# A change to a kernel

A Trainium2 kernel in Tile. Each change is traced through the code before it is run; then its result is given, and at the end why.

## The inputs

From the reference program:

~~~python
D_MODEL = 1024
BATCH = 1
SEQ = 512
DEPTH = 1
N_MIXERS = 4
QBLOCK = 128
NORM_EPS = 1e-6
NEG_BIG = -1e30
F32 = jnp.float32
DA_HEADS = 8
DA_HEAD_DIM = 64
DA_IN_WIDTH = 3 * DA_HEADS * 2 * DA_HEAD_DIM
NSA_HEADS = 16
NSA_KV_GROUPS = 2
NSA_HEAD_DIM = 64
NSA_QBLOCK = 64
CMP_BLOCK = 32
CMP_STRIDE = 16
CMP_HIDDEN = 256
SEL_BLOCK = 64
N_SELECT = 8
WINDOW = 512
NSA_IN_WIDTH = NSA_HEADS * NSA_HEAD_DIM + 6 * NSA_KV_GROUPS * NSA_HEAD_DIM + 3 * NSA_HEADS
GDN_HEADS = 8
GDN_HEAD_DIM = 128
GDN_CHUNK = 64
GDN_IN_WIDTH = 4 * GDN_HEADS * GDN_HEAD_DIM + 2 * GDN_HEADS
CONV_WIDTH = 4
LRU_WIDTH = D_MODEL
LRU_BLOCKS = 4
LRU_C = 8.0
N_GROUPS = 4
EXPERTS_PER_GROUP = 4
N_EXPERTS = N_GROUPS * EXPERTS_PER_GROUP
TOP_K_IN_GROUP = 2
D_EXPERT = 512
CTX_LEN = 256
GRID_W = 64
F_WIDTH = D_MODEL // 2
F_GROUPS = 4
F_GROUP_DIM = F_WIDTH // F_GROUPS
HEAD_DIM = 64
NA_WIDTH = D_MODEL - F_WIDTH
NA_HEADS = NA_WIDTH // HEAD_DIM
MIX_WIDTH = F_WIDTH + NA_WIDTH
WIN_ROWS_MAX = 8
def setup_inputs(seed=0):
    out = dict(first_inputs(seed))
    for name, value in second_inputs(seed + 1).items():
        if name != "x":
            out[name + "_2"] = value
    return out
def setup_inputs(seed=0):
    import zlib
    import numpy as np
    out = dict(_drawn_inputs(seed))
    spreads = {}
    factors = {'norm_ffn': 2.993,
     'da_q_norm': 4.668,
     'da_k_norm': 3.983,
     'da_lambda_q1': 2.874,
     'da_lambda_k2': 7.724,
     'da_subln': 3.412,
     'moe_b_group': 4.564,
     'moe_b_router': 8.0,
     'ctx_2': 2.855,
     'norm_g_2': 7.559,
     'b_ada_2': 3.702,
     'q_norm_g_2': 8.0,
     'k_norm_g_2': 8.0,
     'rel_bias_2': 40.174}
    for name, (base, spread) in spreads.items():
        noise = np.random.default_rng([zlib.crc32(name.encode()), seed]).standard_normal(out[name].shape)
        drawn = base * np.exp(spread * noise) if base else spread * noise
        out[name] = jnp.asarray(drawn.astype(out[name].dtype))
    for name, factor in factors.items():
        out[name] = (out[name] * factor).astype(out[name].dtype)
    return out
~~~

## The kernel

This version passes the check below. Parts that the changes do not touch are left out, as marked.

~~~python
import math
from contextlib import ExitStack
import numpy as np
import concourse.bass as bass
import concourse.tile as tile
from concourse import mybir
from concourse._compat import with_exitstack
F16 = mybir.dt.float16
F32 = mybir.dt.float32
I32 = mybir.dt.int32
AF = mybir.ActivationFunctionType
ALU = mybir.AluOpType
AX = mybir.AxisListType
PSUM = bass.MemoryType.PSUM
DRAM = bass.MemoryType.DRAM
P = 128
T = 512
D = 1024
NT = 4
KD = 8
EPS = 1e-6
NEG = -1e30
SW = 256.0
NE = 16
CAP = 96
NHALF = 257
def _table(items):
    t, n = {}, 0
    for name, w in items:
        t[name] = (n, n + w)
        n += w
    return t, n
COLS, NSMALL = _table((("qg", 1), ("kg", 1), ("subln", 1), ("g2", 8), ("cx", 8), ("cc", 8),
                       ("bada", 24), ("lam", 256), ("rb", 20), ("wr", 160), ("gffn", 8)))
CC, NCST = _table((("ident", 128), ("tri", 128), ("iota", CAP), ("lt4", 16), ("rc", 20), ("e96", NE), ("sel", 2),
                   ("hs", 8), ("gqs", 8), ("gks", 8)))
MASTER0 = 256.0
def _consts():
    c = np.zeros((P, NCST), np.float32)
    def put(name, a):
        c[:, CC[name][0]:CC[name][1]] = np.broadcast_to(np.asarray(a, np.float32), (P, CC[name][1] - CC[name][0]))
# ... lines 42 to 50 left out
        cs = np.clip(qc - 8, 0, 48)
# ... lines 52 to 57 left out
    put("rc", np.concatenate([3.0 - np.arange(4), np.tile(1.0 - np.arange(4), 4)]))
# ... lines 59 to 68 left out
    cs = np.concatenate([np.cos(ang), -np.sin(ang[:, :256])], 1)
    cs = cs.reshape(2, P, 513).transpose(1, 0, 2).reshape(P, 1026)
# ... lines 71 to 77 left out
def _window(rel):
    q = np.arange(P)
    k = np.arange(256)
    dr = k[None, :] % 8 - q[:, None] % 8 + 7
    dc = np.clip(k[None, :] // 8 - 8 - q[:, None] // 8, -15, 15) + 15
    return rel[:, dr, dc].transpose(1, 0, 2).reshape(P, 8 * 256)
@with_exitstack
def block_kernel(ctx: ExitStack, tc: tile.TileContext, a, out, dbg=None):
    nc = tc.nc
    const = ctx.enter_context(tc.tile_pool(name="const", bufs=1))
    big = ctx.enter_context(tc.tile_pool(name="big", bufs=1))
    wk = ctx.enter_context(tc.tile_pool(name="wk", bufs=1))
    tiny = ctx.enter_context(tc.tile_pool(name="tiny", bufs=3))
    psm = ctx.enter_context(tc.tile_pool(name="psm", bufs=3, space=PSUM))
    pst = ctx.enter_context(tc.tile_pool(name="pst", bufs=2, space=PSUM))
    pss = ctx.enter_context(tc.tile_pool(name="pss", bufs=3, space=PSUM))
    dram = ctx.enter_context(tc.tile_pool(name="dram", bufs=1, space=DRAM))
    def bank(kind, name):
        return {"mm": psm, "tp": pst, "sc": pss}[kind].tile([P, 512], F32, tag=kind, name=name)
    def slot(name, dt=F32):
        t = big.tile([P, 2048], F32, tag="slot", bufs=18, name=name)
        return t if dt == F32 else t.bitcast(dt)
    class View:
        def __init__(self, parts):
            self.parts, self.n = parts, parts[0].shape[1]
        def __getitem__(self, idx):
            k = idx[1]
            if isinstance(k, slice):
                assert (k.stop - 1) // self.n == k.start // self.n
                i = k.start // self.n
                return self.parts[i][(idx[0], slice(k.start - i * self.n, k.stop - i * self.n)) + idx[2:]]
            return self.parts[k // self.n][(idx[0], k % self.n) + idx[2:]]
    def rows(name, n=NT):
        return View([slot(f"{name}{i}").rearrange("p (t d) -> p t d", t=2) for i in range(n // 2)])
    def hl_slots(name):
        ts = [slot(f"{name}{i}", F16).rearrange("p (v k t) -> p v k t", v=2, k=4) for i in range(2)]
        return ts, View([t[:, 0] for t in ts]), View([t[:, 1] for t in ts])
    def w4(name, dt=F32):
        t = wk.tile([P, D], F32, tag="w4", bufs=5, name=name)
        return t if dt == F32 else t.bitcast(dt)
    def w2(name):
        return wk.tile([P, 512], F32, tag="w2", bufs=6, name=name)
    def sqt(name):
        return wk.tile([P, 512], F32, tag="sq", bufs=2, name=name)
    def h15(name):
        return wk.tile([P, 768], F16, tag="h15", bufs=5, name=name)
    def mm(o, lhsT, rhs, start, stop):
        nc.tensor.matmul(o, lhsT=lhsT, rhs=rhs, start=start, stop=stop)
    def mm3(o, lh, ll, rh, rl, first, last):
        mm(o, lh, rh, first, False)
        mm(o, lh, rl, False, False)
        mm(o, ll, rh, False, last)
    def stt(o, in0, sc, in1, op0=ALU.mult, op1=ALU.add):
        return nc.vector.scalar_tensor_tensor(o, in0, sc, in1, op0=op0, op1=op1)
    def hilo(h, l, src, scale=1.0):
        nc.scalar.activation(h, src, AF.Copy, scale=scale)
        if isinstance(scale, float) and scale == 1.0:
            return nc.vector.tensor_tensor(l, src, h, op=ALU.subtract)
        return stt(l, src, scale, h, op1=ALU.subtract)
    x_in = rows("x_in")
    cst = const.tile([P, NCST], F32, name="cst")
    gmixB = w4("gmixB")
    sm = const.tile([P, NSMALL], F32, name="sm")
    def S(name, i=0, n=1):
        lo = COLS[name][0]
        return sm[:, lo + i:lo + i + n]
    def K(name, i=0, n=None):
        lo, hi = CC[name]
        return cst[:, lo + i:(hi if n is None else lo + i + n)]
    ident = K("ident")
    mhalf = const.tile([P, 8], F32, name="mhalf")
    nc.gpsimd.memset(mhalf, -0.5)
    def load(src, name, parts=1, q=None, between=()):
        n = 2048 // src.shape[2]
        ts = [slot(f"{name}{i}") for i in range(-(-src.shape[1] // n))]
        step = max(n // parts, 1)
        for i in range(0, src.shape[1], step):
            w = min(step, src.shape[1] - i)
            o = ts[i // n][:, i % n * src.shape[2]:(i % n + w) * src.shape[2]].rearrange("p (k n) -> p k n", k=w)
            (q or nc.sync).dma_start(o, src[:, i:i + w])
            if i // step < len(between):
                between[i // step]()
        return ts
    def cols(w, c):
        return w[:, c * 512:(c + 1) * 512].rearrange("(k p) n -> p k n", p=P)
    def rsqrt(ss, n, mult, eps, name):
        u = tiny.tile([P, n], F32, tag=f"rs{n}", name=name + "u")
        nc.vector.tensor_scalar(u, ss, mult, eps, op0=ALU.mult, op1=ALU.add)
        r = tiny.tile([P, n], F32, tag=f"rr{n}", name=name + "r")
        nc.gpsimd.tensor_tensor(r, u, mhalf[:, :n], op=ALU.pow)
        return r
    def row_squares(src, name):
        ss = tiny.tile([P, 1], F32, tag="ss", name=name + "ss")
        junk = sqt(name + "j").bitcast(F16)
        nc.scalar.activation(junk, src, AF.Square, accum_out=ss)
        return ss
    def row_rstd(src, name, scale=1.0):
        ss = row_squares(src, name)
        return rsqrt(ss, 1, 1.0 / (D * scale * scale), EPS / (scale * scale), name)
    def transpose_to(o, in_, n=P):
        nc.tensor.transpose(o, in_, ident[:n, :n])
    def flip_half(src, h, l, t, nm, scale, g):
        pt = bank("tp", f"{nm}{t}{g}")
        for k in range(4):
            transpose_to(pt[:, k * P:(k + 1) * P], src[:, (g * 4 + k) * P:(g * 4 + k + 1) * P])
        o = (slice(None), slice(g * 4, g * 4 + 4), slice(t * P, (t + 1) * P))
        hilo(h[o], l[o], pt.rearrange("p (k t) -> p k t", k=4), scale)
    def flip_rows(src, h, l, t, nm, scale):
        for g in range(2):
            flip_half(src, h, l, t, nm, scale, g)
    class Fill:
        def __init__(self, gen, total):
            self.gen, self.total, self.done, self.live = gen, total, 0, True
        def step(self, n=1):
            for _ in range(n):
                if self.live:
                    try:
                        next(self.gen)
                        self.done += 1
                    except StopIteration:
                        self.live = False
        def upto(self, frac):
            while self.live and self.done < frac * self.total:
                self.step()
        def drain(self):
            while self.live:
                self.step()
    def run_all(*gens):
        for g in gens:
            for _ in g:
                pass
    class Weights:
        def __init__(self, src, name, scale=SW, parts=1, q=None, between=(), pool=()):
            self.r = load(src, name, parts, q, between)
            self.s = []
            self.name, self.scale, self.pool, self.i = name, scale, pool, 0
            self.pieces = 2 * len(self.r)
        def piece(self, n=1):
            for _ in range(n):
                if self.i == self.pieces:
                    return
                f, c = self.i // 2, slice(self.i % 2 * 1024, self.i % 2 * 1024 + 1024)
                if len(self.s) == f:
                    self.s.append(slot(f"{self.name}s{f}", F16).rearrange("p (v n) -> p v n", v=2))
                h, l, r = self.s[f][:, 0, c], self.s[f][:, 1, c], self.r[f][:, c]
                if self.i in self.pool:
                    nc.scalar.activation(r, r, AF.Copy, scale=self.scale)
                    nc.scalar.activation(h, r, AF.Copy)
                    nc.gpsimd.tensor_tensor(l, r, h, op=ALU.subtract)
                else:
                    hilo(h, l, r, self.scale)
                self.i += 1
        @property
        def w(self):
            self.piece(self.pieces)
            return [View([t[:, v].rearrange("p (k n) -> p k n", n=512) for t in self.s]) for v in range(2)]
    DQ = 1.0 / (64.0 * SW)
    def heads_norm(ps, o, name, desc):
        sq = sqt(name + "sq")
        nc.scalar.activation(sq, ps, AF.Square)
        ss = tiny.tile([P, 8], F32, tag="ss8", name=name + "ss8")
        nc.vector.reduce_sum(ss, sq.rearrange("p (h d) -> p h d", d=64), axis=AX.X)
        r = rsqrt(ss, 8, 1.0 / 64, EPS / (desc * desc), name)
        return lambda: nc.vector.tensor_tensor(o.rearrange("p (h d) -> p h d", d=64), ps.rearrange("p (h d) -> p h d", d=64),
                                               r[:, :, None].to_broadcast([P, 8, 64]), op=ALU.mult)
    def pairs_T(nats, gain, th, tl, name):
        n = len(nats) * P
        for j in range(4):
            pt = bank("tp", f"{name}p{j}")
            for t, nat in enumerate(nats):
                transpose_to(pt[:, t * P:(t + 1) * P], nat[:, j * P:(j + 1) * P])
            hilo(th[:, j, :n], tl[:, j, :n], pt[:, :n], gain(j))
            yield
    def project(ah, al, t, w, name, kk=range(KD), every=KD, dense=False, then=()):
        ps = bank("sc" if dense and (t + dense) % 2 == 0 else "mm", name)
        s = slice(t * P, (t + 1) * P)
        for i, k in enumerate(kk):
            mm3(ps, ah[:, k, s], al[:, k, s], w[0][:, k, :], w[1][:, k, :], k == kk[0], k == kk[-1])
            if i % every == every - 1 and k != kk[-1]:
                yield
                while then:
                    then.pop()()
        return ps
    def turn(norm, nat, s, o, row=None):
        def go():
            norm()
            if row is not None:
                v = nat.rearrange("p (h d) -> p h d", d=64)
                nc.vector.tensor_tensor(v, v, row[:, None, :].to_broadcast([P, 8, 64]), op=ALU.mult)
            hilo(s[:, :512], s[:, 512:], nat, 64.0 if row is None else 1.0)
            nc.sync.dma_start_transpose(o, s)
        return go
    def proj_heads(ah, al, n, w, gain, th, tl, desc, nm, nxt, every, late, done=None, dense=False, pop=1, turned=None, row=None):
        nats = []
        scale = []
# ... lines 273 to 291 left out
    def proj_plain(ah, al, n, w, evac, nm, nxt, every, late, dense=False):
        for t in range(n):
            ps = yield from project(ah, al, t, w.w, f"{nm}{t}", every=every, dense=dense)
            if t == 0 and late:
                yield from late.pop()
            evac(t, ps)
            if nxt:
                nxt.piece(-(-4 // n))
            yield
    _, hTh, hTl = hl_slots("hT")
    W = {}
    start = ExitStack()
    start.enter_context(tc.manual_schedule())
    def load_x(t):
        nc.sync.dma_start(x_in[:, t, :], a["x"][t * P:(t + 1) * P, :])
# ... lines 307 to 314 left out
    def x_scale(t):
        rs0[t] = row_rstd(x_in[:, t, :], f"n{t}")
    def x_norm(t):
        stt(x_in[:, t, :], x_in[:, t, :], rs0[t], gmixB, op1=ALU.mult)
    def x_flip(t, g):
        flip_half(x_in[:, t, :], hTh, hTl, t, "hp", 64.0, g)
    def q0_part(t, p):
        if p == 0:
            q0ps[t] = bank("sc" if t == 3 else "mm", f"q0{t}")
        w = W["q0"].s[p // 2].rearrange("p v (k n) -> p v k n", n=512)
        ts = slice(t * P, (t + 1) * P)
        for k in (2 * p, 2 * p + 1):
            mm3(q0ps[t], hTh[:, k, ts], hTl[:, k, ts], w[:, 0, k % 4, :], w[:, 1, k % 4, :], k == 0, k == KD - 1)
    def x_half(t):
        x_flip(t, 0)
        x_flip(t, 1)
# ... lines 331 to 359 left out
    lp = const.tile([P, 2], F32, name="lp")
# ... lines 361 to 364 left out
    csil = const.tile([P, KD, 32], F32, name="csil")
# ... lines 366 to 368 left out
    le = const.tile([P, 2], F32, name="le")
    nc.scalar.activation(le, lp, AF.Exp)
    lam = const.tile([P, 1], F32, name="lam")
    lt = const.tile([P, 1], F32, name="lt")
    nc.vector.tensor_sub(lt, le[:, 0:1], le[:, 1:2])
    nc.vector.tensor_scalar(lam, lt, 0.2, -1.0, op0=ALU.add, op1=ALU.mult)
    gq = const.tile([P, 8], F32, name="gq")
    gk = const.tile([P, 8], F32, name="gk")
# ... lines 377 to 380 left out
    wog = const.tile([P, 1], F32, name="wog")
    nc.vector.tensor_scalar_mul(wog, S("subln"), 0.8 * SW)
    tri = const.tile([P, P], F16, name="tri")
    nc.vector.tensor_copy(tri, K("tri"))
    ones = const.tile([P, P], F16, name="ones")
    nc.gpsimd.memset(ones, 1.0)
    misc = const.tile([P, 1152], F32, tag="misc", name="misc_a")
# ... lines 388 to 393 left out
    QK = [None, None]
# ... lines 395 to 408 left out
        def evac(t, ps):
            hilo(vh[:, t, :], vl[:, t, :], ps, 1.0 / SW)
        yield from proj_plain(hTh, hTl, NT, W[f"v{hf}"], evac, f"v{hf}", nxt, every, late, not hf)
    def qkslot(hf):
        QK[hf] = [slot(f"{x}k{hf}", F16).rearrange("p (v j t) -> p v j t", v=2, j=4) for x in "qk"]
    def attention(hf, fill, last=None):
        qh, ql, kh, kl = (x[:, v] for x in QK[hf] for v in range(2))
        vh, vl = vx[hf][:, 0], vx[hf][:, 1]
        steps = [(h, i) for h in range(4) for i in range(NT)]
# ... lines 418 to 420 left out
        def scores(h, i):
            n = P * (i + 1)
            nm = f"{hf * 4 + h}{i}"
            pscs = [bank("sc", f"s{nm}{c}") for c in range(2)]
            for step in range(3):
                for c in range(2):
                    r = slice(c * 64, c * 64 + 64)
                    A = (qh, qh, ql)[step]
                    B = (kh, kl, kh)[step]
                    mm(pscs[c][:, :n], A[r, h, i * P:(i + 1) * P], B[r, h, :n], step == 0, step == 2)
            st[h, i] = pscs
        def soft1(h, i):
# ... lines 433 to 436 left out
            if i == 0:
                sums_h[h] = tiny.tile([P, 2, 4], F32, tag="sums", name="sums" + nm)
            sums = sums_h[h]
            pex = []
            for c, ps in enumerate(st[h, i]):
                z = w2(f"z{nm}{c}")
                mx = tiny.tile([P, 1], F32, tag="mx", name=f"mx{nm}{c}")
# ... lines 444 to 448 left out
        def soft2(h, i):
            n = P * (i + 1)
            nm = f"{hf * 4 + h}{i}"
            pex, sums = st[h, i], sums_h[h]
            rho = tiny.tile([P, 1], F32, tag="rho", name="rho" + nm)
            nc.vector.reciprocal(rho, sums[:, 1, i:i + 1])
            nc.vector.tensor_scalar(rho, rho, sums[:, 0, i:i + 1], lam, op0=ALU.mult, op1=ALU.mult)
            stt(pex[0][:, :n], pex[1][:, :n], rho, pex[0][:, :n])
            st[h, i] = pex[0]
        def flip(h, i):
            n = P * (i + 1)
            nm = f"{hf * 4 + h}{i}"
            pd = st[h, i]
            pt = bank("tp", "pt" + nm)
            for b in range(i + 1):
                transpose_to(pt[:, b * P:(b + 1) * P], pd[:, b * P:(b + 1) * P])
            pth, ptl = h15("pth" + nm), h15("ptl" + nm)
            hilo(pth[:, :n], ptl[:, :n], pt[:, :n], 256.0)
            st[h, i] = (pth, ptl)
        def values(h, i):
            if i == 0:
                pos[h] = bank("mm", f"o{hf * 4 + h}")
            pth, ptl = st.pop((h, i))
            hs = slice(h * P, (h + 1) * P)
            for b in range(i + 1):
                bs = slice(b * P, (b + 1) * P)
                mm3(pos[h][:, i * P:(i + 1) * P], pth[:, bs], ptl[:, bs], vh[:, b, hs], vl[:, b, hs], b == 0, b == i)
        def norm_o(h):
# ... lines 477 to 480 left out
            ss = tiny.tile([P, 4], F32, tag="oss", name=f"oss{head}")
            nc.vector.reduce_sum(ss, sq.rearrange("p (h d) -> p h d", d=P), axis=AX.X)
            ep = tiny.tile([P, 4], F32, tag="oep", name=f"oep{head}")
# ... lines 484 to 488 left out
        def scale_o(h):
            head = hf * 4 + h
            po, r = pos[h]
            on = w2(f"on{head}")
            nc.vector.tensor_tensor(on.rearrange("p (h d) -> p h d", d=P), po.rearrange("p (h d) -> p h d", d=P),
                                    r[:, :, None].to_broadcast([P, 4, P]), op=ALU.mult)
            pos[h] = on
        def flip_o(h):
            head = hf * 4 + h
            on = pos.pop(h)
            pt = bank("tp", f"ot{head}")
            for i in range(NT):
                transpose_to(pt[:, i * P:(i + 1) * P], on[:, i * P:(i + 1) * P])
            hilo(oTh[:, head, :].rearrange("p (c r) -> p c r", r=8), oTl[:, head, :].rearrange("p (c r) -> p c r", r=8),
                 pt.rearrange("p (r c) -> p c r", r=8))
# ... lines 504 to 526 left out
    mod = const.tile([P, 24, 2], F32, name="mod")
    aff = const.tile([P, 2, KD], F32, name="aff")
# ... lines 529 to 531 left out
        ps = bank("sc", f"adap{n}")
# ... lines 533 to 545 left out
    def modulated():
        ada = {n: modulation(n) for n in range(4)}
        order = (2, 3, 0, 1)
        for n in order[:2]:
            next(ada[n])
        for i in range(4):
            yield from ada[order[i]]
            if i + 2 < 4:
                next(ada[order[i + 2]])
            if i == 3:
                for v in range(2):
                    stt(aff[:, v, :], mod[:, 8:16, v], 1.0, S("g2", 0, 8), op0=ALU.add, op1=ALU.mult)
# ... lines 558 to 564 left out
    def both():
        for i, _ in enumerate(proj_qkv(1, 2, None)):
            if i % 4 == 0:
                side.step()
            yield
# ... lines 570 to 572 left out
    XP = rows("XP")
    yps = {}
    def out_part(t, c, half, kk):
        if kk[0] == 0:
            yps[t, c] = bank("sc" if half and c else "mm", f"y{half}{t}{c}")
        s = slice(t * P, (t + 1) * P)
        wh, wl = ws[half].w
        for k in kk:
            mm3(yps[t, c], oTh[:, half * 4 + k, s], oTl[:, half * 4 + k, s], wh[:, 2 * k + c, :], wl[:, 2 * k + c, :], k == 0, k == 3)
    def out_add(t, c):
        cs = slice(c * 512, (c + 1) * 512)
        stt(XP[:, t, cs], yps[t, c], 1.0 / (64.0 * SW), XP[:, t, cs])
    def out_rows(t, c, half):
        out_part(t, c, half, [0, 1])
        if half == 0:
            yield
        out_part(t, c, half, [2, 3])
        out_add(t, c)
        yield
    def spread(col, o, nm):
        for c in range(2):
            ps = bank("mm", f"{nm}{c}")
            for q in range(4):
                mm(ps[:, q * P:(q + 1) * P], col(c * 4 + q).to_broadcast([P, P]), ident, True, True)
            nc.scalar.activation(o[:, c * 512:(c + 1) * 512], ps, AF.Copy)
            yield
    def wout(i):
        return Weights(a["da_w_out"][i * 512:(i + 1) * 512].rearrange("(k p) n -> p k n", p=P), f"wo{i}", wog)
    EW = []
    POOLED = {(0, 0): range(4), (0, 1): (0, 1), (0, 2): (3,)}
    def ahead(limit, q=None):
        while len(EW) < 3 * NE and sum(w.i < w.pieces for w in EW) < limit:
            e, j = divmod(len(EW), 3)
            nm = ("w_gate", "w_up", "w_down")[j]
            EW.append(Weights(a[nm][e].rearrange("(k p) n -> p k n", p=P), f"{nm}{e}", q=q, pool=POOLED.get((e, j), ())))
    def behind():
        xp = a["x"].rearrange("(r c) d -> c r d", r=8)
        for t in range(NT):
            nc.sync.dma_start(XP[:, t, :], xp[16 * t:16 * t + 16])
        ws.append(wout(1))
        for i in range(8):
            yield from out_rows(i // 2, i % 2, 0)
            if i >= 4:
                ws[1].piece(1)
    ws.append(wout(0))
    ws[0].piece(4)
    def split(i, n=1):
        for i in range(i, i + n):
            EW[i // 4].piece()
    def early(i):
        if i == 0:
            ahead(3)
        split((0, 2, 4)[i], (2, 2, 1)[i])
        if i < 2:
            out_part(i, 0, 1, [0, 1, 2])
            out_part(i, 1, 1, [0, 1, 2])
        else:
            out_part(2, 1, 1, [0, 1, 2])
    def behind1():
        for i, _ in enumerate(behind()):
            if i % 1 == 0:
                side.step()
            yield
        side.drain()
    attention(1, Fill(behind1(), 16), early)
    gates = {n: View([t.rearrange("p (k n) -> p k n", k=4) for t in load(cols(a["w_ada"], n), f"ada{n}")]) for n in (4, 5)}
    gp, gr, gm = {}, {}, {}
    def gates_mm(n):
        gp[n] = bank("sc", f"adap{n}")
        for k in range(KD):
            j = k % 4
            mm(gp[n][32 * j:32 * j + 32, :], csil[:, k, :], gates[n][:, k, :], k < 4, k >= 4)
    def gates_rows(n):
        gr[n] = sqt(f"ar{n}")
        nc.scalar.activation(gr[n], gp[n], AF.Copy)
    def gates_cols(n):
        gm[n] = bank("sc", f"modp{n}")
        for q in range(4):
            mm(gm[n][:, q * 2:q * 2 + 2], gr[n][:, q * P:(q + 1) * P], K("sel"), True, True)
    def gates_add(n):
        nc.vector.tensor_tensor(mod[:, n * 4:n * 4 + 4, :], gm[n][:, :8].rearrange("p (n v) -> p n v", v=2),
                                S("bada", n * 4, 4)[:, :, None].to_broadcast([P, 4, 2]), op=ALU.add)
    gainB = w4("gainB")
    nc.gpsimd.dma_start(gainB, a["norm_ffn"].partition_broadcast(P))
    XSh = const.tile([P, NT * D], F16, tag="late", name="XSh").rearrange("p (t d) -> p t d", t=NT)
    XS = [[XSh[:, t, :], w2(f"XSl{t}").bitcast(F16)] for t in range(NT)]
    y_d = dram.tile([NE * CAP, D], F32, name="y_d")
    x1_d = dram.tile([T, D], F32, name="x1_d")
    gx_d = dram.tile([1, D], F32, name="gx_d")
    x2_d = dram.tile([T, D], F32, name="x2_d")
    lgp = bank("mm", "lgp")
    xTs = {}
    rs = {}
    def row_norm(t):
        nc.scalar.dma_start(x1_d[t * P:(t + 1) * P, :], XP[:, t, :])
        rs[t] = row_rstd(XP[:, t, :], f"m{t}", 64.0)
    xg = {}
    def gained(t):
        xg[t] = w4(f"xs{t}")
        nc.vector.tensor_tensor(xg[t], XP[:, t, :], gainB, op=ALU.mult)
    def split_rows(t):
        nc.scalar.activation(XS[t][0], xg[t], AF.Copy, scale=rs[t])
        stt(XS[t][1], xg[t], rs[t], XS[t][0], op1=ALU.subtract)
    def scaled_rows(t):
        xs = w4(f"xs{t}")
        stt(xs, XP[:, t, :], rs[t], gainB, op1=ALU.mult)
        nc.scalar.activation(XS[t][0], xs, AF.Copy)
        nc.gpsimd.tensor_tensor(XS[t][1], xs, XS[t][0], op=ALU.subtract)
    def flip_x(t, g):
        if g == 0:
            xTs[t] = w4(f"xT{t}").rearrange("p (k t) -> p k t", k=KD)
        pt = bank("tp", f"xTp{t}{g}")
        for k in range(4):
            transpose_to(pt[:, k * P:(k + 1) * P], XP[:, t, (g * 4 + k) * P:(g * 4 + k + 1) * P])
        o, i = xTs[t][:, g * 4:g * 4 + 4, :], pt.rearrange("p (k t) -> p k t", k=4)
        if g == 0:
            nc.scalar.activation(o, i, AF.Copy)
        else:
            nc.vector.tensor_copy(o, i)
    lgq = {}
    def last_logits():
        lgq[0] = bank("sc", "lgq")
        return lgq[0][:, :20]
    def logits(t):
        o = lgp[:, t * 20:(t + 1) * 20] if t < NT - 1 else last_logits()
        for k in range(KD):
            mm(o, xTs[t][:, k, :], wrg[:, k, :], k == 0, k == KD - 1)
    route = ExitStack()
    route.enter_context(tc.manual_schedule())
    def out_rest(t, c):
        out_part(t, c, 1, [3] if t < 2 or (t, c) == (2, 1) else range(4))
        out_add(t, c)
    if dbg == "x1":
        for t in range(NT):
            out_rest(t, 0)
            out_rest(t, 1)
            nc.sync.dma_start(out[t * P:(t + 1) * P, :], XP[:, t, :])
        return
    mk = const.tile([P, 1152], F32, tag="misc", name="misc_m")
    off = [0]
    def t3(shape, dt=F32):
        n = int(np.prod(shape))
        v = mk[:, off[0]:off[0] + n]
        off[0] += n
        if dt != F32:
            v = v.bitcast(dt)[:, :n]
        if len(shape) > 1:
            names = "abcd"[:len(shape)]
            v = v.rearrange(f"p ({' '.join(names)}) -> p {' '.join(names)}", **{c: s for c, s in zip(names, shape)})
        return v
    lg = t3([4, 20])
    def biased(t):
        stt(lg[:, t, :], lgp[:, t * 20:(t + 1) * 20] if t < NT - 1 else lgq[0][:, :20], rs[t], S("rb", 0, 20))
    R = t3([4, 5, 4])
    A16 = t3([4, NE], F16)
# ... lines 728 to 731 left out
    def best(o, t, r, op):
        stt(o.rearrange("p (b e) -> p b e", b=4), R[:, t, 1:], r, R[:, t, 0][:, :, None].to_broadcast([P, 4, 4]), op0=op, op1=ALU.is_gt)
    def ranks(lo, hi):
        n = slice(lo * 5, hi * 5)
        w = (hi - lo) * 5
        v = lg[:, lo:hi].rearrange("p t (b e) -> p (t b) e", e=4)
        g = ge[:, n]
        nc.vector.tensor_tensor(g, v[:, :, None, :].to_broadcast([P, w, 4, 4]), v[:, :, :, None].to_broadcast([P, w, 4, 4]),
                                op=ALU.is_ge)
        nc.vector.tensor_tensor(g, g, K("lt4").rearrange("p (e f) -> p e f", e=4)[:, None].to_broadcast([P, w, 4, 4]), op=ALU.mult)
        nc.vector.tensor_tensor(df[:, n, :, :4], g, g.rearrange("p n e f -> p n f e"), op=ALU.subtract)
        nc.vector.reduce_sum(R[:, lo:hi].rearrange("p t b e -> p (t b) e"), df[:, n], axis=AX.X)
        for t in range(lo, hi):
            best(A16[:, t], t, 0.0, ALU.is_lt)
    out_rest(0, 0)
    out_rest(0, 1)
    row_norm(0)
    out_rest(1, 0)
    out_rest(1, 1)
    out_rest(2, 1)
    flip_x(0, 0)
    flip_x(0, 1)
    row_norm(1)
    out_rest(2, 0)
    scaled_rows(0)
    logits(0)
    flip_x(1, 0)
# ... lines 759 to 762 left out
    scaled_rows(1)
    logits(1)
    biased(0)
    flip_x(2, 0)
    flip_x(2, 1)
    out_part(3, 1, 1, range(4))
    scaled_rows(2)
    biased(1)
    out_add(3, 1)
    row_norm(3)
    gained(3)
    logits(2)
    flip_x(3, 0)
    flip_x(3, 1)
    biased(2)
    ranks(0, 3)
    gates_mm(4)
    logits(3)
    gates_mm(5)
    split_rows(3)
    gates_rows(4)
    biased(3)
    ranks(3, 4)
    ahead(5)
    pk = bank("sc", "pk")
    for t in range(NT):
        if t == NT - 1:
            gates_rows(5)
            gates_cols(4)
            gates_cols(5)
        o = pk[:, t * NE:(t + 1) * NE]
        mm(o, tri, A16[:, t, :], True, t == 0)
        for u in range(t):
            mm(o, ones, A16[:, u, :], False, u == t - 1)
    for t in range(NT):
        mm(pk[:, 64:64 + NE], ones, A16[:, t, :], t == 0, t == NT - 1)
    rkp = pk[:, :64].rearrange("p (t e) -> p t e", t=4)
    rkm = t3([4, NE])
    stt(rkm, A16, -4096.0, rkp)
    SE = {}
    def chosen(se, rank):
        nc.vector.tensor_tensor(se, rank.to_broadcast([P, 4, CAP]), K("iota")[:, None, :].to_broadcast([P, 4, CAP]),
                                op=ALU.is_equal)
    def slots_of(e):
        SE[e] = h15(f"se{e}")[:, :4 * CAP].rearrange("p (t c) -> p t c", t=4)
        chosen(SE[e], rkm[:, :, e:e + 1])
    def picked(pt, se, g):
        for k in range(4):
            ds_ = slice((g * 4 + k) * P, (g * 4 + k + 1) * P)
            for t in range(NT):
                for v in range(2):
                    mm(pt[:, k * CAP:(k + 1) * CAP], XS[t][v][:, ds_], se[:, t, :], t + v == 0, t + v == NT)
    DG = 1.0 / (64.0 * SW)
    HS = 16.0
    W4 = 4 * CAP
    xgs, ht, psg = {}, {}, {}
    def pick(e):
        h, l = h15(f"xgh{e}"), h15(f"xgl{e}")
        for g in range(2):
            pt = bank("tp", f"xgp{e}{g}")
            picked(pt, SE[e], g)
            last = hilo(h[:, g * W4:(g + 1) * W4], l[:, g * W4:(g + 1) * W4], pt[:, :W4])
        xgs[e] = [v.rearrange("p (k t) -> p k t", k=KD) for v in (h, l)]
        return last
    def hidden(e, j, nxt):
        wh, wl = EW[3 * e + j].w
        h, l = xgs[e]
        ps = bank("mm", f"gu{j}_{e}")
        for m in range(4):
            ms = slice(m * P, (m + 1) * P)
            o = ps[:, m * CAP:(m + 1) * CAP]
            for k in range(KD):
                mm(o, wh[:, k, ms], h[:, k, :], k == 0, False)
                mm(o, wh[:, k, ms], l[:, k, :], False, False)
                mm(o, wl[:, k, ms], h[:, k, :], False, k == KD - 1)
            if nxt:
                nxt.piece()
        psg[e, j] = ps
    def silu(e):
        sg = w2(f"sg{e}")
        nc.scalar.activation(sg[:, :W4], psg[e, 0][:, :W4], AF.Silu, scale=DG)
        ht[e] = sg
    def gated(e):
        sg = ht[e]
        stt(sg[:, :W4], psg[e, 1][:, :W4], DG * HS, sg[:, :W4], op1=ALU.mult)
        hx = h15(f"hx{e}")
        hilo(hx[:, :W4], hx[:, W4:], sg[:, :W4])
        ht[e] = hx
    def down(e, nxt):
        hh, hl = ht[e][:, :W4], ht[e][:, W4:]
        wh, wl = EW[3 * e + 2].w
        y = w4(f"y{e}")
        for c in range(2):
            ps = bank("sc", f"yp{e}{c}")
            for f in range(4):
                fs = slice(f * CAP, (f + 1) * CAP)
                mm3(ps[:CAP, :], hh[:, fs], hl[:, fs], wh[:, 2 * f + c, :], wl[:, 2 * f + c, :], f == 0, f == 3)
            if nxt:
                nxt.piece(2)
            cs = slice(c * 512, (c + 1) * 512)
            nc.scalar.activation(y[:CAP, cs], ps[:CAP, :], AF.Copy, scale=1.0 / (HS * SW))
        nc.gpsimd.dma_start(y_d[e * CAP:(e + 1) * CAP, :], y[:CAP, :])
    slots_of(0)
    split(6, 2)
    routed = pick(0)
    split(8, 4)
    route.close()
    rest = ExitStack()
    rest.enter_context(tc.issue_after(routed.ins))
    slots_of(1)
    gates_add(4)
    gates_add(5)
    lgg = lg[:, :, 0:4]
    mg = t3([4])
    nc.vector.reduce_max(mg, lgg, axis=AX.X)
    OH = t3([2, 4, NE])
# ... lines 879 to 885 left out
    ex = t3([4, 4])
    nc.vector.tensor_tensor(ex, lgg, mg[:, :, None].to_broadcast([P, 4, 4]), op=ALU.subtract)
    nc.scalar.activation(ex, ex, AF.Exp)
    gate = t3([4])
# ... lines 890 to 895 left out
    den = t3([4])
    nc.vector.tensor_scalar(den, dl, 1.0, None, op0=ALU.add)
    nc.vector.reciprocal(den, den)
    nc.vector.tensor_tensor(wt[:, 0, :], den, gate, op=ALU.mult)
# ... lines 900 to 911 left out
    posi = t3([2, 4], I32)
    stt(posi, rsel, CAP - 1.0, esel, op0=ALU.min)
    wmain = t3([2, 4])
    stt(wmain, rsel, float(CAP), wt, op0=ALU.is_lt, op1=ALU.mult)
    rest.close()
    for e in range(NE - 2):
        hidden(e, 0, EW[3 * e + 1])
# ... lines 919 to 923 left out
        if e > 0:
            down(e - 1, nxt)
        else:
            nxt.piece(4)
        ahead(5)
        hidden(e, 1, EW[3 * e + 2])
        ahead(5)
        gated(e)
    tail = ExitStack()
    tail.enter_context(tc.manual_schedule())
    e = NE - 2
    hidden(e, 0, EW[3 * e + 1])
# ... lines 936 to 951 left out
    XP = rows("XQ")
# ... lines 953 to 964 left out
    with tc.If(most > CAP):
# ... lines 966 to 970 left out
        y2_d = dram.tile([CAP, D], F32, name="y2_d")
# ... lines 972 to 1019 left out
    def fetch(t):
        for j in range(2):
            nc.gpsimd.indirect_dma_start(out=yg[j][:, t, :], out_offset=None, in_=y_d[:, :],
                                         in_offset=bass.IndirectOffsetOnAxis(ap=posi[:, j, t:t + 1], axis=0))
    def combined(t):
        for j in range(2):
            stt(XP[:, t, :], yg[j][:, t, :], wmain[:, j, t:t + 1], XP[:, t, :])
# ... lines 1027 to 1034 left out
    cnT = const.tile([P, 4096], F16, tag="late", name="cnT")
    cnh, cnl = (cnT[:, i * 2048:(i + 1) * 2048].rearrange("p (k t) -> p k t", k=KD) for i in range(2))
    def context_cols(k):
        pt = bank("tp", f"cnp{k}")
        for t in range(2):
            transpose_to(pt[:, t * P:(t + 1) * P], crow[t][:, k * P:(k + 1) * P])
        u = sqt(f"cnu{k}")[:, :256]
        nc.scalar.activation(u, pt[:, :256], AF.Identity, scale=aff[:, 1, k:k + 1], bias=mod[:, k, 1:2])
        hilo(cnh[:, k, :], cnl[:, k, :], u, 16.0)
# ... lines 1044 to 1049 left out
    def row_scale(t):
        rr[t] = row_rstd(XP[:, t, :], f"xn{t}")
        nc.scalar.dma_start(x2_d[t * P:(t + 1) * P, :], XP[:, t, :])
    def row_affine(t):
        x = w4(f"xr{t}")
        stt(x, XP[:, t, :], rr[t], AB[0], op1=ALU.mult)
        nc.vector.tensor_tensor(x, x, AB[1], op=ALU.add)
        xr[t] = x
    def row_flip(t):
        flip_rows(xr[t], xh, xl, t, "xnp", 16.0)
    def evac_vc(t, ps):
        hilo(vch[:, t, :], vcl[:, t, :], ps, 1.0 / SW)
    late = []
    cps = {}
    def project_c(nm, t, kk=range(KD)):
        if kk[0] == 0:
            cps[nm, t] = bank("sc" if nm == "vc" else "mm", f"{nm}{t}")
        w = W[nm[0]].w
        s = slice(t * P, (t + 1) * P)
        for k in kk:
            mm3(cps[nm, t], cnh[:, k, s], cnl[:, k, s], w[0][:, k, :], w[1][:, k, :], k == 0, k == KD - 1)
    def load_bias(j):
        nb = lc[:, 1024:1536]
        nc.gpsimd.dma_start(nb, a["nbias"][:, j * 512:(j + 1) * 512])
        nc.gpsimd.tensor_scalar(nb, nb, 2048.0, None, op0=ALU.mult)
# ... lines 1075 to 1117 left out
    maskb = const.tile([P, 1152], F32, tag="misc", name="misc_b")
    mask = maskb[:, :768]
    nc.sync.dma_start(mask, a["mask"])
    lc = const.tile([P, 2048], F32, tag="late", name="late_b")
# ... lines 1122 to 1126 left out
    gxc = const.tile([P, KD], F32, name="gxc")
# ... lines 1128 to 1143 left out
        ps = bank("sc" if i % 2 else "mm", f"vx{b}")
# ... lines 1145 to 1155 left out
        ps = bank("sc" if t % 2 else "mm", f"ng{t}")
# ... lines 1157 to 1161 left out
    cT, cTh, cTl = hl_slots("cT")
    dfg = lc[:, 1536:1792].bitcast(F16).rearrange("p (v n) -> p v n", v=2)
    yT = slot("yT", F16).rearrange("p (v g t) -> p v g t", v=2, g=4)
    SC = 1.0 / 65536.0
    def fourier():
# ... lines 1167 to 1220 left out
        nys = const.tile([1, 257], F16, name="nys")
# ... lines 1222 to 1248 left out
        def fouriered(t):
            s = slice(t * P, (t + 1) * P)
            ps = bank("mm", f"fo{t}")
            for g in range(4):
                mm3(ps, yT[:, 0, g, s], yT[:, 1, g, s], f4.w[0][:, g, :], f4.w[1][:, g, :], g == 0, g == 3)
            yield
            fg = fos[t]
            stt(fg[:, 512:], ps, D2, fg[:, :512], op1=ALU.mult)
            src = fg[:, :512].bitcast(F16)
            hilo(src[:, :512], src[:, 512:], fg[:, 512:], 4.0)
            nc.sync.dma_start_transpose(cT[0].rearrange("p v k t -> p (v k) t")[:, :, s], src)
            yield
# ... lines 1261 to 1272 left out
    ISC = 1.0 / 2048.0
    KEYS = [[(0, 448, 64), (64, 0, 192)], [(0, 64, 256)], [(0, 192, 256)], [(0, 320, 192), (192, 0, 64)]]
    VB = [[0, 1], [1, 2], [2, 3], [3, 0]]
    def neighbours(fill):
        steps = [(j, t) for j in range(4) for t in range(NT)]
        st, pos = {}, {}
        ring = [slot(f"ring{i}", F16).rearrange("p (v c n) -> p v c n", v=2, c=2) for i in range(2)]
        def scores(j, t):
            pscs = [bank("sc", f"ns{t}{j}{c}") for c in range(2)]
            for (o, s0, n), (bh, bl) in [(x, (kxh, kxl)) for x in KEYS[t]] + [((256, 0, 256), (kch, kcl))]:
                for step in range(3):
                    for c in range(2):
                        r = slice(c * 64, c * 64 + 64)
                        A = (qxh, qxh, qxl)[step]
                        B = (bh, bl, bh)[step]
                        mm(pscs[c][:, o:o + n], A[r, j, t * P:(t + 1) * P], B[r, j, s0:s0 + n], step == 0, step == 2)
            st[j, t] = pscs
        def soft(j, t):
            if t == 0:
                if j > 0:
                    load_bias(j)
                pos[j, "b"] = lc[:, 1024:1536]
                pos[j, "s"] = tiny.tile([P, 8], F32, tag="nsum", name=f"nsum{j}")
            sums = pos[j, "s"]
            zs = []
            for c in range(2):
                nm = f"n{j}{t}{c}"
                m = nbm[c]
                if t != 2:
                    v = (0, 1, 1, 2)[t] * 256
                    nc.gpsimd.tensor_tensor(m[:, :256], pos[j, "b"][:, c * 256:(c + 1) * 256], mask[:, v:v + 256], op=ALU.add)
                z = w2("z" + nm)
                mx = tiny.tile([P, 1], F32, tag="mx", name="mx" + nm)
                nc.vector.tensor_tensor_reduce(out=z, in0=st[j, t][c], in1=m, scale=-ISC, scalar=3e38, op0=ALU.add,
                                               op1=ALU.min, accum_out=mx)
                nc.scalar.activation(z, z, AF.Exp, bias=mx, scale=-1.0, accum_out=sums[:, 2 * t + c:2 * t + c + 1])
                nc.scalar.activation(ring[t % 2][:, 0, c, :512], z, AF.Copy, scale=256.0)
                zs.append(z)
            st[j, t] = zs
        def flip(j, t):
            for c in range(2):
                src = ring[t % 2][:, 0, c]
                stt(src[:, 512:], st[j, t][c], 256.0, src[:, :512], op1=ALU.subtract)
                nc.sync.dma_start_transpose(ring[t % 2][:, 1, c].rearrange("p (b q) -> p b q", q=P), src)
        def values(j, t):
            if t == 0:
                pos[j] = bank("mm", f"na{j}")
            for c in range(2):
                pth, ptl = (ring[t % 2][:, 1, c, v * 512:(v + 1) * 512] for v in range(2))
                hs = slice((2 * j + c) * 64, (2 * j + c + 1) * 64)
                os_ = slice((2 * t + c) * 64, (2 * t + c + 1) * 64)
                for b in range(4):
                    bs = slice(b * P, (b + 1) * P)
                    vh, vl, vb = (vxh, vxl, VB[t][b]) if b < 2 else (vch, vcl, b - 2)
                    mm3(pos[j][:, os_], pth[:, bs], ptl[:, bs], vh[:, vb, hs], vl[:, vb, hs], b == 0, b == 3)
        def gated_o(j):
            rc = tiny.tile([P, 8], F32, tag="nrc", name=f"nrc{j}")
            nc.vector.reciprocal(rc, pos[j, "s"])
            nc.vector.tensor_scalar(rc, rc, 1.0 / 4096.0, None, op0=ALU.mult)
            on = sqt(f"non{j}")
            nc.vector.tensor_tensor(on.rearrange("p (h d) -> p h d", d=64), pos[j].rearrange("p (h d) -> p h d", d=64),
                                    rc[:, :, None].to_broadcast([P, 8, 64]), op=ALU.mult)
            nc.vector.tensor_tensor(on.rearrange("p (t d) -> p t d", t=4), on.rearrange("p (t d) -> p t d", t=4),
                                    ng[:, :, j * P:(j + 1) * P], op=ALU.mult)
            pos[j] = on
        def flip_o(j):
            pt = bank("tp", f"nT{j}")
            for t in range(NT):
                transpose_to(pt[:, t * P:(t + 1) * P], pos[j][:, t * P:(t + 1) * P])
            hilo(cTh[:, 4 + j, :], cTl[:, 4 + j, :], pt, 4.0)
        n = len(steps)
        for s in range(n + 5):
            if s < n:
                scores(*steps[s])
            fill.upto((s + 0.4) / (n + 1))
            if 2 <= s < n + 2:
                values(*steps[s - 2])
            if s < n:
                soft(*steps[s])
            if s >= 3 and (s - 3) % 4 == 3 and s - 3 < n:
                gated_o(steps[s - 3][0])
            fill.upto((s + 0.8) / (n + 1))
            if s < n:
                flip(*steps[s])
            if s >= 4 and (s - 4) % 4 == 3 and s - 4 < n:
                flip_o(steps[s - 4][0])
        fill.drain()
    neighbours(Fill(fourier(), 72))
    gB = w4("gB")
    nc.gpsimd.dma_start(gB, gx_d[0, :].partition_broadcast(P))
    W["o1"] = Weights(cols(a["w_out"], 1), "bo1")
    XP = rows("XR")
    for t in range(NT):
        nc.sync.dma_start(XP[:, t, :], x2_d[t * P:(t + 1) * P, :])
    ow = [W["o0"].w, W["o1"].w]
    op = out.rearrange("(r c) d -> c r d", r=8)
    for t in range(NT):
        s = slice(t * P, (t + 1) * P)
        for c in range(2):
            ps = bank("mm", f"z{t}{c}")
            o = w2(f"out{t}{c}")
            end = (t, c) == (NT - 1, 1)
            for i, w in ((0, 384), (384, 128)) if end else ((0, 512),):
                ns = slice(i, i + w)
                if i:
                    ps = bank("sc", "zlast")
                for k in range(KD):
                    mm3(ps[:, ns], cTh[:, k, s], cTl[:, k, s], ow[c][0][:, k, ns], ow[c][1][:, k, ns], k == 0, k == KD - 1)
                cs = slice(c * 512 + i, c * 512 + i + w)
                nc.vector.tensor_tensor(o[:, ns], ps[:, ns], gB[:, cs], op=ALU.mult)
                nc.vector.tensor_tensor(XP[:, t, cs], XP[:, t, cs], o[:, ns], op=ALU.add)
                if end:
                    nc.sync.dma_start(op[16 * t:16 * t + 16, :, cs], XP[:, t, cs])
            if t == NT - 1 and c == 0:
                nc.sync.dma_start(op[16 * t:16 * t + 16, :, :512], XP[:, t, :512])
        if t < NT - 1:
            nc.sync.dma_start(op[16 * t:16 * t + 16], XP[:, t, :])
def host_arrays(i):
    f = lambda n: np.asarray(i[n])
    rep = lambda v: np.broadcast_to(np.asarray(v).reshape(1, -1), (P, np.size(v)))
    colT = lambda v: np.asarray(v).reshape(-1, P).T
    parts = {
        "qg": np.tile(f("da_q_norm")[0], 2)[:, None],
        "kg": np.tile(f("da_k_norm")[0], 2)[:, None],
        "subln": f("da_subln")[0][:, None],
        "g2": colT(f("norm_g_2")[0]),
        "cx": colT(f("c_2")[0]),
        "cc": colT(f("c_ctx_2")),
        "bada": colT(f("b_ada_2")[0]),
        "lam": rep(np.concatenate([f("da_lambda_q1")[0], f("da_lambda_k1")[0], f("da_lambda_q2")[0], f("da_lambda_k2")[0]])),
        "rb": rep(np.concatenate([f("moe_b_group")[0], f("moe_b_router")[0]])),
        "wr": np.concatenate([f("moe_w_group")[0], f("moe_w_router")[0]], 1).reshape(KD, P, 20).transpose(1, 0, 2).reshape(P, 160),
        "gffn": colT(f("norm_ffn")[0]),
    }
    return {
        "x": f("x")[0], "small": np.concatenate([parts[n] for n in COLS], 1), **_consts(),
        "da_w_in": f("da_w_in")[0], "da_w_out": f("da_w_out")[0], "norm_mix": f("norm_mix")[0], "norm_ffn": f("norm_ffn")[0],
        "w_gate": f("moe_w_gate")[0], "w_up": f("moe_w_up")[0], "w_down": f("moe_w_down")[0],
        "w_ada": f("w_ada_2")[0], "w_in": f("w_in_2")[0], "w_four": f("w_four_2")[0], "w_out": f("w_out_2")[0],
        "ctx": f("ctx_2")[0], "g2rows": np.ascontiguousarray(rep(np.concatenate([f("q_norm_g_2")[0], f("k_norm_g_2")[0]]))), "nbias": _window(f("rel_bias_2")[0]),
    }
def kernel(**inputs):
# ... lines 1415 to 1419 left out
    for n, v in arrays.items():
        aps[n[3:]] = nc.dram_tensor(n, v.shape, mybir.dt.from_np(v.dtype), kind="ExternalInput").ap()
    out = nc.dram_tensor("out", (T, D), F32, kind="ExternalOutput").ap()
# ... lines 1423 to 1427 left out
~~~

## The check

Each version is built for the chip and then run in the instruction-level simulator with its race detector on. The run must end, and the outputs must be finite and agree with the reference within bounds. A version can fail by a data race, a semaphore race, a deadlock, NaN or inf, wrong values, a read of memory that it has not written, or a refusal by the build. The simulator fills memory that was never written with NaN and refuses most reads of bytes that still belong to an earlier tile. Tile gives a tile its slot at its first write; tiles of one tag take their slots in the order in which the code first writes them, while other ready work may be reordered; a deadlock over slots is found when the kernel is built.

## Change 1, to the kernel above

~~~diff
--- before.py
+++ after.py
@@ -670,14 +670,18 @@
     def gained(t):
         xg[t] = w4(f"xs{t}")
         nc.vector.tensor_tensor(xg[t], XP[:, t, :], gainB, op=ALU.mult)
-    def split_rows(t):
+    def high_rows(t):
         nc.scalar.activation(XS[t][0], xg[t], AF.Copy, scale=rs[t])
+    def low_rows(t):
         stt(XS[t][1], xg[t], rs[t], XS[t][0], op1=ALU.subtract)
     def scaled_rows(t):
-        xs = w4(f"xs{t}")
-        stt(xs, XP[:, t, :], rs[t], gainB, op1=ALU.mult)
-        nc.scalar.activation(XS[t][0], xs, AF.Copy)
-        nc.gpsimd.tensor_tensor(XS[t][1], xs, XS[t][0], op=ALU.subtract)
+        xg[t] = w4(f"xs{t}")
+        stt(xg[t], XP[:, t, :], rs[t], gainB, op1=ALU.mult)
+        if t < 2:
+            halves(t)
+    def halves(t):
+        nc.scalar.activation(XS[t][0], xg[t], AF.Copy)
+        (nc.gpsimd if t == 2 else nc.vector).tensor_tensor(XS[t][1], xg[t], XS[t][0], op=ALU.subtract)
     def flip_x(t, g):
         if g == 0:
             xTs[t] = w4(f"xT{t}").rearrange("p (k t) -> p k t", k=KD)
@@ -745,7 +749,9 @@
             best(A16[:, t], t, 0.0, ALU.is_lt)
     out_rest(0, 0)
     out_rest(0, 1)
+    gates_mm(4)
     row_norm(0)
+    gates_rows(4)
     out_rest(1, 0)
     out_rest(1, 1)
     out_rest(2, 1)
@@ -769,27 +775,23 @@
     scaled_rows(2)
     biased(1)
     out_add(3, 1)
+    gained(3)
     row_norm(3)
-    gained(3)
     logits(2)
     flip_x(3, 0)
     flip_x(3, 1)
+    halves(2)
     biased(2)
     ranks(0, 3)
-    gates_mm(4)
     logits(3)
+    gates_cols(4)
     gates_mm(5)
-    split_rows(3)
-    gates_rows(4)
+    high_rows(3)
     biased(3)
     ranks(3, 4)
     ahead(5)
     pk = bank("sc", "pk")
     for t in range(NT):
-        if t == NT - 1:
-            gates_rows(5)
-            gates_cols(4)
-            gates_cols(5)
         o = pk[:, t * NE:(t + 1) * NE]
         mm(o, tri, A16[:, t, :], True, t == 0)
         for u in range(t):
@@ -807,11 +809,11 @@
         SE[e] = h15(f"se{e}")[:, :4 * CAP].rearrange("p (t c) -> p t c", t=4)
         chosen(SE[e], rkm[:, :, e:e + 1])
     def picked(pt, se, g):
-        for k in range(4):
-            ds_ = slice((g * 4 + k) * P, (g * 4 + k + 1) * P)
-            for t in range(NT):
+        for t in range(NT):
+            for k in range(4):
+                ds_ = slice((g * 4 + k) * P, (g * 4 + k + 1) * P)
                 for v in range(2):
-                    mm(pt[:, k * CAP:(k + 1) * CAP], XS[t][v][:, ds_], se[:, t, :], t + v == 0, t + v == NT)
+                    mm(pt[:, k * CAP:(k + 1) * CAP], XS[t][v][:, ds_], se[:, t, :], t + k + v == 0, t + k + v == NT + 3)
     DG = 1.0 / (64.0 * SW)
     HS = 16.0
     W4 = 4 * CAP
@@ -863,8 +865,11 @@
             nc.scalar.activation(y[:CAP, cs], ps[:CAP, :], AF.Copy, scale=1.0 / (HS * SW))
         nc.gpsimd.dma_start(y_d[e * CAP:(e + 1) * CAP, :], y[:CAP, :])
     slots_of(0)
+    low_rows(3)
+    gates_rows(5)
     split(6, 2)
     routed = pick(0)
+    gates_cols(5)
     split(8, 4)
     route.close()
     rest = ExitStack()
@@ -1342,51 +1347,80 @@
             hilo(cTh[:, 4 + j, :], cTl[:, 4 + j, :], pt, 4.0)
         n = len(steps)
         for s in range(n + 5):
+            if s == n - 1:
+                break
             if s < n:
                 scores(*steps[s])
-            fill.upto((s + 0.4) / (n + 1))
+            fill.upto((s + 0.4) / (n - 0.5))
             if 2 <= s < n + 2:
                 values(*steps[s - 2])
             if s < n:
                 soft(*steps[s])
             if s >= 3 and (s - 3) % 4 == 3 and s - 3 < n:
                 gated_o(steps[s - 3][0])
-            fill.upto((s + 0.8) / (n + 1))
+            fill.upto((s + 0.8) / (n - 0.5))
             if s < n:
                 flip(*steps[s])
             if s >= 4 and (s - 4) % 4 == 3 and s - 4 < n:
                 flip_o(steps[s - 4][0])
         fill.drain()
+        W["o1"] = Weights(cols(a["w_out"], 1), "bo1")
+        begin()
+        scores(*steps[n - 1])
+        values(*steps[n - 3])
+        soft(*steps[n - 1])
+        flip(*steps[n - 1])
+        XR.append(rows("XR"))
+        for t in range(NT):
+            nc.sync.dma_start(XR[0][:, t, :], x2_d[t * P:(t + 1) * P, :])
+        z_part(0, 0, range(4))
+        W["o1"].piece(1)
+        values(*steps[n - 2])
+        z_part(1, 0, range(4))
+        flip_o(2)
+        z_part(2, 0, range(4))
+        W["o1"].piece(1)
+        values(*steps[n - 1])
+        gated_o(3)
+        W["o1"].piece(2)
+        z_part(3, 0, range(4))
+        flip_o(3)
+        z_part(0, 1, range(4))
+    zs, XR = {}, []
+    zone = ExitStack()
+    def begin():
+        nc.gpsimd.dma_start(gB, gx_d[0, :].partition_broadcast(P))
+        zone.enter_context(tc.manual_schedule())
+    def z_part(t, c, kk, ns=slice(0, 512)):
+        if kk[0] == 0:
+            zs[t, c] = bank("sc" if c == 0 and t < 3 else "mm", f"z{t}{c}")
+        s = slice(t * P, (t + 1) * P)
+        ow = W[f"o{c}"].w
+        for k in kk:
+            mm3(zs[t, c][:, ns], cTh[:, k, s], cTl[:, k, s], ow[0][:, k, ns], ow[1][:, k, ns], k == 0, k == KD - 1)
+    op = out.rearrange("(r c) d -> c r d", r=8)
+    def z_rows(t, c, ns=slice(0, 512)):
+        o = w2(f"out{t}{c}")
+        cs = slice(c * 512 + ns.start, c * 512 + ns.stop)
+        nc.vector.tensor_tensor(o[:, ns], zs[t, c][:, ns], gB[:, cs], op=ALU.mult)
+        nc.vector.tensor_tensor(XR[0][:, t, cs], XR[0][:, t, cs], o[:, ns], op=ALU.add)
+        nc.sync.dma_start(op[16 * t:16 * t + 16, :, cs], XR[0][:, t, cs])
+    gB = w4("gB")
     neighbours(Fill(fourier(), 72))
-    gB = w4("gB")
-    nc.gpsimd.dma_start(gB, gx_d[0, :].partition_broadcast(P))
-    W["o1"] = Weights(cols(a["w_out"], 1), "bo1")
-    XP = rows("XR")
     for t in range(NT):
-        nc.sync.dma_start(XP[:, t, :], x2_d[t * P:(t + 1) * P, :])
-    ow = [W["o0"].w, W["o1"].w]
-    op = out.rearrange("(r c) d -> c r d", r=8)
-    for t in range(NT):
-        s = slice(t * P, (t + 1) * P)
-        for c in range(2):
-            ps = bank("mm", f"z{t}{c}")
-            o = w2(f"out{t}{c}")
-            end = (t, c) == (NT - 1, 1)
-            for i, w in ((0, 384), (384, 128)) if end else ((0, 512),):
-                ns = slice(i, i + w)
-                if i:
-                    ps = bank("sc", "zlast")
-                for k in range(KD):
-                    mm3(ps[:, ns], cTh[:, k, s], cTl[:, k, s], ow[c][0][:, k, ns], ow[c][1][:, k, ns], k == 0, k == KD - 1)
-                cs = slice(c * 512 + i, c * 512 + i + w)
-                nc.vector.tensor_tensor(o[:, ns], ps[:, ns], gB[:, cs], op=ALU.mult)
-                nc.vector.tensor_tensor(XP[:, t, cs], XP[:, t, cs], o[:, ns], op=ALU.add)
-                if end:
-                    nc.sync.dma_start(op[16 * t:16 * t + 16, :, cs], XP[:, t, cs])
-            if t == NT - 1 and c == 0:
-                nc.sync.dma_start(op[16 * t:16 * t + 16, :, :512], XP[:, t, :512])
-        if t < NT - 1:
-            nc.sync.dma_start(op[16 * t:16 * t + 16], XP[:, t, :])
+        z_part(t, 0, range(4, KD))
+        z_rows(t, 0)
+    z_part(0, 1, range(4, KD))
+    z_rows(0, 1)
+    for t in range(1, NT - 1):
+        z_part(t, 1, range(KD))
+        z_rows(t, 1)
+    t = NT - 1
+    for i, w in ((0, 384), (384, 128)):
+        zs.pop((t, 1), None)
+        z_part(t, 1, range(KD), slice(i, i + w))
+        z_rows(t, 1, slice(i, i + w))
+    zone.close()
 def host_arrays(i):
     f = lambda n: np.asarray(i[n])
     rep = lambda v: np.broadcast_to(np.asarray(v).reshape(1, -1), (P, np.size(v)))
~~~

### Trace

1. The hunks in order.
   - Router helpers: `split_rows` becomes `high_rows` plus `low_rows`. `scaled_rows` keeps its tile in `xg[t]`, and a new `halves` writes both parts of `XS[t]` (tag w4; XSl in tag w2).
   - Sequence: `gates_mm(4)` and `gates_rows(4)` move ahead (banks "sc", tag "sq"). `gained(3)` moves before `row_norm(3)`, and `gates_cols(4)` follows `logits(3)`.
   - `picked`: loops t, k, v, with one start and one stop per bank.
   - After `slots_of(0)`: `low_rows(3)`, `gates_rows(5)`; after `pick(0)`: `gates_cols(5)`.
   - `neighbours`: breaks at s = 15, drains the fill, then runs the last steps interleaved with `z_part` ("sc", "mm", slots, sync queue).
   - Output: `z_part`, `z_rows`, `XR` and `gB` replace the final loop.

2. `picked`, flags. `start = t + k + v == 0` holds only at (0,0,0), and `t + k + v == NT + 3` (7) only at (3,3,1). Does k = 1 at t = 0 then add to stale PSUM? Its columns are 96:192 of the same 2 KiB bank (4*96 = 384 columns). The Trainium skill's PSUM page says a first matmul clears the written-bits of the whole bank in every quadrant it writes; `XS[t][v][:, ds_]` has 128 columns, so all four quadrants. (0,0,0) is first on TensorE, whose matmuls run in program order. So (0,1,0) overwrites with bits clear, and (0,1,1) adds. At (2,2,1) the bits are set and it adds. No second start falls in the bank before the last matmul. Each column group gets its eight terms exactly, and the evacuation reads `pt[:, :W4]`, all written.

3. Who writes `XS` before `picked`? For t = 0 and 1, `scaled_rows` calls `halves` at once, with the subtract on VectorE: SBUF fp32 and fp16 inputs, legal. For t = 2 `halves(2)` comes after `flip_x(3, 1)`. For t = 3 `high_rows(3)` and `low_rows(3)` both precede `routed = pick(0)`. The XSl first writes keep order 0, 1, 2, 3. `gained(3)` follows `out_add(3, 1)`, and `row_norm(3)` only reads XP, so the swap changes no value.

4. w4, five buffers. First writes stay xT0, xs0, xT1, xs1, xT2, xs2, xs3, xT3. xs2 now lives to `halves(2)`. When xs3 is written, gainB, xT2 and xs2 can be live, four with xs3. At xT3, gainB has had its last read in `gained(3)` and xT2 ends with `logits(2)`, earlier on TensorE. So xs2, xs3, xT3 remain, and xT3 need not wait for `halves(2)` behind it on ScalarE. It fits.

5. "sq", two buffers. ar4 is held from `gates_rows(4)` to `gates_cols(4)`. Do the later `row_squares` junk tiles stall? Slots come from a free pool, so the m1, m2 and m3 junk tiles take the other buffer in turn; each is dead once its own ScalarE instruction ends. ar5 comes after those, and ar4 ends before it. The waits all point backward.

6. "sc", three banks. `early` leaves y01, y11, y21 in all three. `gates_mm(4)` needs y01 back: `out_rest(0, 1)` reads it out on VectorE just before. adap4 ends at `gates_rows(4)`. y31 takes a bank freed by the earlier adds. Then lgq, modp4, adap5 fill three. pk waits for lgq, freed by `biased(3)`, which precedes it. modp5 needs one more while modp4 waits for `gates_add(4)`: adap5 is freed by `gates_rows(5)`, before `gates_cols(5)`. No cycle forms.

7. Can `gates_mm(4)` in its early place wait for weights whose slots are freed only by later TensorE work? Visible slots still held at the ada loads: XP 2, oT about 2 (allocation not printed), wo1 split 2, EW raw 4 and split 3: 13. The four ada slots make 17 of 18, and the rest of attention's slots end before this place. Lines of attention are left out, so the sum is not exact, but nothing printed shows a wait on later work.

8. `neighbours` by hand, n = 16. Trip s = 0 runs `scores`, `soft`, `flip` of step 0. Trip s = 7 runs `values` of step 5 and `flip_o(0)`. Trip s = 14 runs step 14, `values` of 12, and `gated_o(2)`. The break drops s = 15 to 20. Their work was step 15, values 13, 14, 15, `flip_o(2)`, `gated_o(3)`, `flip_o(3)`. Each appears once in the tail. `gated_o(3)` follows `values(*steps[n - 1])`.

9. Ring. `values` of 13 reads `ring[1]` before `flip` of 15 rewrites it, as in the old order. `values` of 14 reads `ring[0]` from `flip` of 14. Tile carries the waits for the transposing DMAs; all of the shown ones issue from the sync queue.

10. Are `cTh[:, k]` for k = 0..3 complete when `z_part(0, 0, range(4))` reads them? They come from `fouriered`'s transposes into `cT[0]`, and `fill.drain()` has traced all of them. Parts 4..7 come from `flip_o`; `flip_o(3)` precedes every `range(4, KD)`.

11. Banks in the tail. Step 15's scores take two "sc", z00 the third. z10 and z20 take the two that `soft` of step 15 frees; that VectorE work stands ahead of them and waits for nothing later. "mm" holds na3, z30 and z01, exactly three. z11 needs na3's bank, freed by `gated_o(3)`. z21 can use z30's or z01's bank after `z_rows`. For t = 3, `z_part` gives columns 384:512 a fresh bank, so VectorE's read of the first is in another bank.
    Each z bank has one start, at k == 0, and its second half adds.

12. Slots: o1 raw 2, XR 2, o1 split 2, o0 at most 4, ring 2, cT 2. The q, k, v and context operands take an estimated five; those allocations are left out. If XR must wait, it stands on the sync queue after step 15's transpose, and `values` of 14 and 15 need no piece of o1. So TensorE can free the operands without it; no cycle appears.

13. New names. `gB` is made before `neighbours` runs and filled in `begin()` before `z_rows`. `XR[0]` is loaded from `x2_d` before the adds. `zs` inside `soft` is its own local. `W["o0"].w` splits any missing piece. The half-row store form `op[..., cs]` existed before. The names z31 and out31 occur twice; whether the builder objects is not shown.

14. Weighing: no fault was found. The riskiest access is the interleaved accumulation in `picked`, closed by the single start clearing the whole bank. The remaining risk is slot pressure in unprinted lines and in the manually ordered tail. The forecast is that it passes.

Verdict before the run: it passes the check (chance of passing: 80 in 100).

### Result

The version passed the check. It also gave the right result on a Trainium2 chip.

## Why change 1 passed

A near version deadlocked:

~~~text
DeadlockException: Deadlock detected!
Tile adap4_2810 (needed by I-2811, InstMatmult from kernel.py::125) is waiting for a slot of tag 'sc' of pool 'pss' (bufs=3); all of that tag's slots are held by y101_2724, y111_2753, y121_2767.
Tile w_up10_3052 (needed by I-3054, InstDMACopy from kernel.py::157) is waiting for a slot of tag 'slot' of pool 'big' (bufs=18); all of that tag's slots are held by XP0_1910, XP1_1911, ada40_2784, ada41_2785, ada50_2788, ada51_2789, oT1_740, w_down00_2703, w_down01_2704, w_gate0s0_2707, w_gate0s1_2736, w_gate10_3048, w_gate11_3049, w_up00_2699, w_up01_2700, w_up0s0_2763, wo1s0_2393, wo1s1_2608.
[cut]
~~~

From that version to this one:

~~~diff
--- before.py
+++ after.py
@@ -748,7 +748,7 @@
         for t in range(lo, hi):
             best(A16[:, t], t, 0.0, ALU.is_lt)
-    gates_mm(4)
     out_rest(0, 0)
     out_rest(0, 1)
+    gates_mm(4)
     row_norm(0)
     gates_rows(4)
@@ -814,5 +814,5 @@
                 ds_ = slice((g * 4 + k) * P, (g * 4 + k + 1) * P)
                 for v in range(2):
-                    mm(pt[:, k * CAP:(k + 1) * CAP], XS[t][v][:, ds_], se[:, t, :], t + v == 0, t + v == NT)
+                    mm(pt[:, k * CAP:(k + 1) * CAP], XS[t][v][:, ds_], se[:, t, :], t + k + v == 0, t + k + v == NT + 3)
     DG = 1.0 / (64.0 * SW)
     HS = 16.0
~~~

The easiest place to break is `gates_mm(4)`, moved up among the `out_rest` calls. `early` opens three banks of tag "sc" with `out_part(i, 1, 1, [0, 1, 2])` for i = 0 and 1 and `out_part(2, 1, 1, [0, 1, 2])`. Pool `pss` has `bufs=3`, so all three are taken. A bank returns only after its group's last matmul and its `out_add`.

The near version put `gates_mm(4)` before `out_rest(0, 0)`. Its message has `adap4` waiting for "sc", held by y101, y111 and y121, which are those three groups. The code is under `tc.manual_schedule()`, so the matmuls that finish them stood behind the waiting one on TensorE. The second wait, `w_up10`, likely follows: its 18 holders include `oT1`, `wo1s0` and `wo1s1`, which the same stalled `out_rest` matmuls read.

In this version `out_rest(0, 1)` stands first. It finishes y101, and its `out_add` on VectorE reads the bank out, so `adap4` gets it. The other line that differs sets flags in `picked` and takes no slot, so it has no part in this deadlock. It mends a second fault that the failed build kept from running: with `t + v == 0`, each k at t = 0 starts again and clears the bank's written-bits, so by the rule in step 2 the t = 0 terms of k = 0, 1 and 2 would be overwritten at t = 1. The kernel before the change was protected by calling `gates_mm(4)` only after `ranks(0, 3)`, long after every `out_rest`.

The rule is that a tile cannot wait for a slot whose release needs later work on its own in-order engine. It comes from the code and the message. The build, simulator and chip runs passed.

The trace in hindsight. The forecast was right. Step 6 decided it: `early` fills all three "sc" banks, and `gates_mm(4)` gets y01's bank because `out_rest(0, 1)` stands just before. The near version's message confirms those three holders.

Step 7 rested on left-out lines and the guess "oT about 2". At the near version's stall only `oT1` is listed, which gives 12 slots, 16 with the four ada tiles; the listed `w_gate1` pair makes 18. Step 12's "estimated five" is also a guess. The pass settles both doubts about slots, and step 13's doubt over the repeated names z31 and out31: the builder accepts them.

To carry over. When a matmul that needs a new PSUM bank is moved earlier in a manually ordered stretch, count the open groups of its tag at that point, and check that one is finished and read out by instructions placed before it.
